# A change to a kernel

A Trainium2 kernel in raw Bass. Each change is traced through the code before it is run; then its result is given, and at the end why.

## The inputs

From the reference program:

~~~python
D_MODEL = 1024
BATCH = 1
SEQ = 256
DEPTH = 2
SSM_HEAD_DIM = 64
SSM_HEADS = 16
SSM_INNER = SSM_HEADS * SSM_HEAD_DIM
SSM_GROUPS = 2
SSM_STATE = 128
SSM_CHUNK = 64
GDN_HEADS = 8
GDN_HEAD_DIM = 128
GDN_INNER = GDN_HEADS * GDN_HEAD_DIM
GDN_CHUNK = 64
RWKV_HEAD_DIM = 64
RWKV_HEADS = 16
RWKV_INNER = RWKV_HEADS * RWKV_HEAD_DIM
RWKV_DECAY_LORA = 64
RWKV_ICLR_LORA = 64
RWKV_GATE_LORA = 128
RWKV_GN_EPS = 64e-5
CONV_K = 4
N_BRANCH = 3
FFN_DIM = 2816
N_EXPERTS = 8
TOP_K = 2
N_DENSE = (DEPTH + 1) // 2
N_MOE = DEPTH // 2
NORM_EPS = 1e-6
CONV_CH = SSM_INNER + 2 * SSM_GROUPS * SSM_STATE + 3 * GDN_INNER
RWKV_COLS = 3 * RWKV_INNER + RWKV_DECAY_LORA + RWKV_ICLR_LORA + RWKV_GATE_LORA
IN_SPLITS = (CONV_CH, SSM_INNER, SSM_HEADS, GDN_INNER, GDN_HEADS, GDN_HEADS, RWKV_COLS, N_BRANCH * D_MODEL)
N_IN = CONV_CH + SSM_INNER + SSM_HEADS + GDN_INNER + 2 * GDN_HEADS + RWKV_COLS + N_BRANCH * D_MODEL
kernel_name = 'hybrid_ssd_gdn_rwkv7_moe_trunk'
~~~

The reference program's inputs, by name, type and shape:

~~~text
x: float32 [1, 256, 1024]
attn_norm_w: float32 [2, 1024]
w_in: float32 [2, 1024, 13088]
conv_w: float32 [2, 4, 4608]
conv_b: float32 [2, 4608]
ssm_a_log: float32 [2, 16]
ssm_dt_bias: float32 [2, 16]
ssm_d: float32 [2, 16]
ssm_norm_w: float32 [2, 1024]
gdn_a_log: float32 [2, 8]
gdn_dt_bias: float32 [2, 8]
gdn_norm_w: float32 [2, 128]
rwkv_mu: float32 [2, 3328]
rwkv_w0: float32 [2, 1024]
rwkv_w2: float32 [2, 64, 1024]
rwkv_a0: float32 [2, 1024]
rwkv_a2: float32 [2, 64, 1024]
rwkv_g2: float32 [2, 128, 1024]
rwkv_k_k: float32 [2, 1024]
rwkv_k_a: float32 [2, 1024]
rwkv_r_k: float32 [2, 16, 64]
rwkv_ln_w: float32 [2, 1024]
rwkv_ln_b: float32 [2, 1024]
proj_ssm: float32 [2, 1024, 1024]
proj_gdn: float32 [2, 1024, 1024]
proj_rwkv: float32 [2, 1024, 1024]
w_out: float32 [2, 1024, 1024]
ffn_norm_w: float32 [2, 1024]
dense_w_gate: float32 [1, 1024, 2816]
dense_w_up: float32 [1, 1024, 2816]
dense_w_down: float32 [1, 2816, 1024]
moe_router: float32 [1, 1024, 8]
moe_w_gate: float32 [1, 8, 1024, 2816]
moe_w_up: float32 [1, 8, 1024, 2816]
moe_w_down: float32 [1, 8, 2816, 1024]
final_norm_w: float32 [1024]
~~~

## The kernel

This version passes the check below. Parts that the changes do not touch are left out, as marked.

~~~python
import math
from contextlib import ExitStack
import concourse.bass as bass
from concourse import mybir
F32 = mybir.dt.float32
F32R = mybir.dt.float32r
ALU = mybir.AluOpType
ACT = mybir.ActivationFunctionType
AX = mybir.AxisListType
P = 128
D_MODEL, SEQ, DEPTH = 1024, 256, 2
KT = D_MODEL // P
NT = SEQ // P
SSM_HEADS, SSM_P, SSM_GROUPS = 16, 64, 2
GDN_HEADS, GDN_D = 8, 128
RW_HEADS, RW_D, RW_CHUNK = 16, 64, 64
NCH = SEQ // RW_CHUNK
FFN, N_EXP = 2816, 8
FI = FFN // 256
EPS, GN_EPS = 1e-6, 64e-5
DECAY = -math.exp(-0.5)
CONV_COL, Z_COL, DT_COL = 0, 4608, 5632
ZG_COL, AB_COL, RW_COL = 5648, 6672, 6688
LORA_COL, GATE_COL = RW_COL + 3072, RW_COL + 3328
XS, BT_, CT_, QT, KTL, VT, ZT, ZGT, LT, RT, RKT, RVT, MIX_TILES = 0, 8, 10, 12, 20, 28, 36, 44, 52, 54, 62, 70, 78
SGW, AT, GT = QT, KTL, VT
N_CONV = 36
PCOL, _rows = {}, 0
for _name, _n in (("attn_norm_w", 8), ("ffn_norm_w", 8), ("rwkv_mu", 26), ("rwkv_w0", 8), ("rwkv_a0", 8),
                  ("rwkv_k_k", 8), ("rwkv_k_a", 8), ("rwkv_r_k", 8), ("rwkv_ln_w", 8), ("rwkv_ln_b", 8),
                  ("ssm_norm_w", 8), ("gdn_norm_w", 1)):
    PCOL[_name] = _rows
    _rows += _n
ROWS0 = _rows
PCOL["conv_b"], PCOL["conv_w0"], PCOL["conv_w1"], PCOL["final_norm_w"] = P, P + 36, P + 72, P + 108
ROWS1 = 116
PCOL["conv_w2"], PCOL["conv_w3"] = 2 * P, 2 * P + 36
ROWS2 = 72
LEVELS = (1, 2, 4, 8, 16, 32, 64)
class Steps:
    def __init__(self, sem, names, iters):
        assert len(set(names)) == len(names), names
        self.sem, self.names, self.iters, self.next = sem, list(names), iters, 0
    def at(self, it, name):
        return self.sem, it * len(self.names) + (self.names.index(name) + 1)
    def before(self, it):
        return self.sem, it * len(self.names)
    def step(self, name):
        assert self.names[self.next] == name, (self.names[self.next], name)
        self.next = (self.next + 1) % len(self.names)
        return self.sem
def inverse_steps(levels):
    pe, act, dve = ["x1t"], ["x1"], ["c1", "xt1"]
    for b in levels[1:]:
        pe += [f"p{b}", f"q{b}"]
        act += [f"p{b}"]
        dve += [f"c{b}"] + ([f"x{b}"] if b != levels[-1] else []) + [f"xt{b}"]
    return pe, act, dve
GDN_LEVELS, RW_LEVELS = LEVELS, LEVELS[:-1]
GDN_INV, RW_INV = inverse_steps(GDN_LEVELS), inverse_steps(RW_LEVELS)
NORM = dict(pe=["ss"], act=["sq", "ln", "rs", "hi"], dve=["var", "h", "lo"])
PHASES = {
# ... lines 63 to 93 left out
SMALL = 16 * 26
def trunk(nc, x, attn_norm_w, w_in, conv_w, conv_b, ssm_a_log, ssm_dt_bias, ssm_d, ssm_norm_w,
# ... lines 96 to 100 left out
    with ctx:
        def sb(name, shape, dt=F32):
            return ctx.enter_context(nc.sbuf_tensor(name, shape, dt))
        def sem(name):
            return ctx.enter_context(nc.semaphore(name))
        xres = sb("xres", [P, KT, SEQ])
        mix = sb("mix", [P, MIX_TILES, SEQ])
        h_hi, h_lo = sb("h_hi", [P, KT, SEQ], F32R), sb("h_lo", [P, KT, SEQ], F32R)
        y_hi, y_lo = sb("y_hi", [P, KT, SEQ], F32R), sb("y_lo", [P, KT, SEQ], F32R)
        w_raw = sb("w_raw", [P, 3, 2048])
        w_hi, w_lo = sb("w_hi", [P, 3, KT, P], F32R), sb("w_lo", [P, 3, KT, P], F32R)
        ident, ones, halves = sb("ident", [P, P]), sb("ones", [P, P]), sb("halves", [P, P])
        tri, tri64, stri64 = sb("tri", [P, 3, P]), sb("tri64", [P, P]), sb("stri64", [P, P])
        level = sb("level", [P, len(LEVELS), P])
        before = sb("before", [P, 8, 8])
        pcol = sb("pcol", [P, 3 * P])
        one_mu, one_ka = sb("one_mu", [P, 26]), sb("one_ka", [P, 8])
        dskip, dheads = sb("dskip", [P, 8]), sb("dheads", [P, SSM_HEADS])
        srow, scol = sb("srow", [P, SEQ]), sb("scol", [P, NT, P])
        wsm = sb("wsm", [P, KT, 96])
        egc, nbeta = sb("egc", [P, NT, 8]), sb("nbeta", [P, NT, 8])
        nha, credit = sb("nha", [96, 1]), sb("credit", [1, 3])
        hb, ha = sb("hb", [96, 1]), sb("ha", [96, 1])
        WORK = 6400
        work = sb("work", [P, WORK])
        def take(state, n, parts=P):
            a, state[0] = state[0], state[0] + n
            assert state[0] <= WORK, state
            return work[0:parts, a:a + n]
        def mtile(state, n):
            a, state[0] = state[0], state[0] + n
            assert state[0] <= QT, state
            return mix[:, a:a + n, :]
        bank = [ctx.enter_context(nc.psum_tensor(f"bank{i}", [P, 512], F32)) for i in range(8)]
        raw_in = [sem(f"raw_in{i}") for i in range(3)]
        hi_done, lo_done = sem("hi_done"), sem("lo_done")
        slot_free = sem("slot_free")
        bank_free = sem("bank_free")
        silu_done = sem("silu_done")
        act_ready = sem("act_ready")
        sg_done = sem("sg_done")
        down_free = sem("down_free")
        gate_done = sem("gate_done")
        y_split = sem("y_split")
        y_hi_done = sem("y_hi_done")
        small_in = sem("small_in")
        x_in, x_out, lora_in = sem("x_in"), sem("x_out"), sem("lora_in")
        link = sem("gate_products")
        conv_link, shift_link = sem("conv_taps"), sem("shift_first")
        ffn_link = sem("ffn_steps")
        pool_link = sem("const_steps")
        router_in = sem("router_in")
        s = {}
        for name, (iters, engines) in PHASES.items():
            s[name] = {e: Steps(sem(f"{name}_{e}"), names, iters) for e, names in engines.items() if names}
        def finished(eng, phase, layer):
            for st in s[phase].values():
                eng.wait_ge(st.sem, (layer + 1) * st.iters * len(st.names))
        IN_TILES, MERGE_TILES, OUT_TILES, FFN_TILES = 78, 48, 8, 6 * FI
        t_in, t_mrg, t_out, t_ffn, at = [], [], [], [], 0
        for layer in range(DEPTH):
            for starts, n in ((t_in, IN_TILES), (t_mrg, MERGE_TILES), (t_out, OUT_TILES),
                              (t_ffn, FFN_TILES * (1 if layer % 2 == 0 else N_EXP))):
                starts.append(at)
                at += n
        T_END = at
        b_in = [layer * (IN_TILES + MERGE_TILES + OUT_TILES) for layer in range(DEPTH)]
        b_mrg = [b + IN_TILES for b in b_in]
        b_out = [b + MERGE_TILES for b in b_mrg]
        f_it = [0, FI]
        s_in = [layer * 52 for layer in range(DEPTH)]
        def cols(w, c0):
            return w.rearrange("(k p) n -> p k n", p=P)[:, :, c0:c0 + 256] if isinstance(c0, int) \
                else w.rearrange("(k p) n -> p k n", p=P)[:, :, bass.ds(c0, 256)]
        def raw_view(base, kind):
            u = w_raw[:, (base // 2) % 3, :]
            if kind == "c":
                return u.rearrange("p (k n) -> p k n", n=256)[:, :, P * (base % 2):P * (base % 2) + P]
            return u.rearrange("p (j n c) -> p j n c", j=2, c=P)[:, base % 2]
        def ffn_kind(base, l):
            return "r" if base >= t_ffn[l] and (base - t_ffn[l]) % 6 >= 4 else "c"
        def v3(ap, c=P):
            return ap.rearrange("p (n c) -> p n c", c=c)
        def flat(ap):
            return ap.rearrange("p n c -> p (n c)")
# ... lines 186 to 232 left out
        def over(ap, n):
            return ap.rearrange("p (o c) -> p o c", o=1).broadcast_to([ap.shape[0], n, ap.shape[1]])
        block = ctx.enter_context(nc.Block())
        @block.sync
        def _(sp):
            def load(dst, src, arrived):
                sp.dma_start(dst, src).then_inc(arrived, 16)
            def unit(t, src, sub="c"):
                base, rest = t
                u = base // 2
                slot = w_raw[:, u % 3, :]
                if not isinstance(rest, int) or base + rest >= 6:
                    sp.wait_ge(lo_done, rest + (base - 4))
                load(slot.rearrange("p (k n) -> p k n", n=256 if sub == "c" else 1024), src, raw_in[u % 3])
# ... lines 247 to 273 left out
            for l in range(DEPTH):
                if l == 0:
                    sp.wait_ge(*s["setup"]["pool"].at(0, "const"))
                else:
                    sp.wait_ge(down_free, 1 + FI)
                assert 16 * parameters(l) == SMALL
                wi = w_in[l]
# ... lines 281 to 320 left out
            sp.wait_ge(*s["xout"]["dve"].at(0, "c1"))
            sp.dma_start(out[0].rearrange("(t p) d -> p t d", p=P),
                         work[:, 0:2048].rearrange("p (t d) -> p t d", t=NT)).then_inc(x_out, 16)
            sp.wait_ge(x_out, 16)
        @block.gpsimd
        def _(pool):
            st = s["setup"]["pool"]
            for t in (ident, level, before, wsm, hb, ha, srow):
                nc.gpsimd.memset(t[:], 0.0)
            for t in (ones, tri, halves):
                z = nc.gpsimd.memset(t[:], 1.0)
            z.then_inc(pool_link, 1)
            for c, (free, n) in enumerate(((slot_free, 3), (bank_free, 3), (down_free, 1))):
                nc.gpsimd.memset(credit[:, c:c + 1], 0.0).then_inc(free, n)
            pool.wait_ge(pool_link, 1)
            nc.gpsimd.affine_select(out=ident[:], in_=ident[:], compare_op=ALU.not_equal, fill=1.0, base=0,
                                    pattern=[[-1, P]], channel_multiplier=1)
            for n in (0, 2):
                nc.gpsimd.affine_select(out=tri[:, n, :], in_=tri[:, n, :], compare_op=ALU.is_ge, fill=0.0, base=0,
                                        pattern=[[1, P]], channel_multiplier=-1)
            nc.gpsimd.affine_select(out=halves[:, 0:64], in_=halves[:, 0:64], compare_op=ALU.is_ge, fill=0.0, base=63,
                                    pattern=[[0, 64]], channel_multiplier=-1)
            nc.gpsimd.affine_select(out=halves[:, 64:128], in_=halves[:, 64:128], compare_op=ALU.is_ge, fill=0.0,
                                    base=-64, pattern=[[0, 64]], channel_multiplier=1)
            for n, b in enumerate(LEVELS):
                v = level[:, n, :].rearrange("p (m two c) -> p m two c", two=2, c=b)[:, :, 1, :]
                one = nc.gpsimd.memset(v, 1.0)
            for e in range(1, 8):
                z = nc.gpsimd.memset(before[:, e, 0:e], 1.0)
            z.then_inc(pool_link, 1)
            pool.wait_ge(pool_link, 2)
            for n, b in enumerate(LEVELS):
                v = level[:, n, :].rearrange("p (m two c) -> p m two c", two=2, c=b)[:, :, 1, :]
# ... lines 354 to 356 left out
            z.then_inc(pool_link, 1)
            pool.wait_ge(pool_link, 3)
            for n, b in enumerate(LEVELS):
                v = level[:, n, :].rearrange("p (m two c) -> p m two c", two=2, c=b)[:, :, 1, :]
# ... lines 361 to 364 left out
            def split_lo(base, i, kind):
                pool.wait_ge(hi_done, i * 6 + (base + 1))
                nc.gpsimd.tensor_tensor(w_lo[:, base % 3], raw_view(base, kind), w_hi[:, base % 3].bitcast(F32),
                                        ALU.subtract).then_inc(lo_done, 1)
            for l in range(DEPTH):
# ... lines 370 to 372 left out
                for t in range(t_mrg[l], t_ffn[l]):
                    split_lo(t, 0, "c")
                with pool.Fori(0, FI * (1 if l % 2 == 0 else N_EXP)) as i:
                    for j in range(6):
                        split_lo(t_ffn[l] + j, i, "c" if j < 4 else "r")
        @block.scalar
        def _(act):
            def split_hi(base, i, kind):
                u = base // 2
                act.wait_ge(raw_in[u % 3], i * 16 + 16 * (u // 3 + 1))
                act.wait_ge(slot_free, i * 6 + (base + 1))
                nc.scalar.activation(w_hi[:, base % 3], raw_view(base, kind), ACT.Copy).then_inc(hi_done, 1)
            def norm(ph, l, split=True):
                st, it = s[ph], (l if ph != "normf" else 0)
                A, V, T = st["act"], st["dve"], st["pe"]
                nc.scalar.activation(nsq, xres[:], ACT.Square).then_inc(A.step("sq"), 1)
                act.wait_ge(*V.at(it, "var"))
                nc.scalar.activation(nl, nv, ACT.Ln).then_inc(A.step("ln"), 1)
                act.wait_ge(*A.at(it, "ln"))
                nc.scalar.activation(nr, nl, ACT.Exp, scale=-0.5).then_inc(A.step("rs"), 1)
                if split:
                    act.wait_ge(*V.at(it, "h"))
                    nc.scalar.activation(h_hi[:], hf, ACT.Copy).then_inc(A.step("hi"), 1)
            def inverse(st, it, levels, banks, x, pm):
                A, T = st["act"], st["pe"]
                act.wait_ge(*T.at(it, "x1t"))
                nc.scalar.activation(x, bank[banks[0]][:], ACT.Copy).then_inc(A.step("x1"), 1)
                for b in levels[1:]:
                    act.wait_ge(*T.at(it, f"p{b}"))
                    nc.scalar.activation(pm, bank[banks[0]][:], ACT.Copy).then_inc(A.step(f"p{b}"), 1)
            for l in range(DEPTH):
                if l == 0:
                    act.wait_ge(*s["xin"]["dve"].at(0, "c1"))
                else:
                    act.wait_ge(down_free, 1 + FI)
                norm("norm1", l)
                st, it = s["scal"], l
                A, V, T = st["act"], st["dve"], st["pe"]
                act.wait_ge(small_in, SMALL * (l + 1))
                nc.scalar.activation(nha[:], ha[:], ACT.Exp).then_inc(A.step("aexp"), 1)
                act.wait_ge(*V.at(it, "abs"))
                nc.scalar.activation(se, sab, ACT.Exp, scale=-1.0).then_inc(A.step("e"), 1)
# ... lines 415 to 420 left out
                def tile(base, i, silu):
                    split_hi(base + 2, i, ffn_kind(base + 2, l))
                    if silu is not None:
                        n = base - t_in[l]
                        act.wait_ge(bank_free, i * 6 + (3 + b_in[l] + n + 1))
                        nc.scalar.activation(mix[:, silu, :], mix[:, silu, :], ACT.Silu).then_inc(silu_done, 1)
                if l == 0:
                    split_hi(0, 0, "c")
                    split_hi(1, 0, "c")
                with act.Fori(0, N_CONV // 6) as i:
                    for j in range(6):
                        tile(t_in[l] + j, i, i * 6 + j)
                for j in range(18):
                    tile(t_in[l] + N_CONV + j, 0, ZT + j if j < 16 else None)
                with act.Fori(0, 4) as i:
                    for j in range(6):
                        tile(t_in[l] + N_CONV + 18 + j, i, None)
                st = s["ssd"]
                A, V, T = st["act"], st["dve"], st["pe"]
                with act.Fori(0, 8) as i:
                    it = i + 8 * l
                    act.wait_ge(*T.before(it))
                    act.wait_ge(*V.before(it))
                    act.wait_ge(silu_done, s_in[l] + 52)
                    nc.scalar.activation(d_x, mix[:, i, :], ACT.Copy).then_inc(A.step("fix"), 1)
                    act.wait_ge(*V.at(it, "diff"))
                    nc.scalar.activation(d_exp, d_diff, ACT.Exp).then_inc(A.step("exp"), 1)
                st = s["ssdn"]
                A, V, T = st["act"], st["dve"], st["pe"]
                finished(act, "ssd", l)
                for g in range(2):
                    it = 2 * l + g
                    act.wait_ge(*T.before(it))
                    nc.scalar.activation(v3(d_sq, 256), mix[:, ZT + 4 * g:ZT + 4 * g + 4, :], ACT.Square)\
                        .then_inc(A.step("sq"), 1)
# ... lines 456 to 460 left out
                A, V, T = st["act"], st["dve"], st["pe"]
                finished(act, "ssdn", l)
                with act.Fori(0, 4) as i:
                    it = i + 4 * l
                    act.wait_ge(*T.before(it))
                    act.wait_ge(*V.before(it))
                    nc.scalar.activation(v3(g_sq[:, 0:512], 256), mix[:, bass.ds(i * 2 + QT, 2), :], ACT.Square)
                    nc.scalar.activation(v3(g_sq[:, 512:1024], 256), mix[:, bass.ds(i * 2 + KTL, 2), :], ACT.Square)\
# ... lines 469 to 483 left out
                    nc.scalar.activation(g_v1, bank[5][:, 0:256], ACT.Copy).then_inc(A.step("v1"), 1)
                    act.wait_ge(*T.at(it, "o"))
                    nc.scalar.activation(flat(g_o), bank[4][:], ACT.Copy).then_inc(A.step("oc"), 1)
                    act.wait_ge(*A.at(it, "oc"))
                    nc.scalar.activation(g_osq, flat(g_o), ACT.Square).then_inc(A.step("osq"), 1)
                    act.wait_ge(*V.at(it, "oeps"))
                    nc.scalar.activation(g_ov, g_ov, ACT.Ln).then_inc(A.step("oln"), 1)
                    act.wait_ge(*A.at(it, "oln"))
                    nc.scalar.activation(g_ov, g_ov, ACT.Exp, scale=-0.5).then_inc(A.step("ors"), 1)
                st, it = s["lora"], l
                A, T = st["act"], st["pe"]
                finished(act, "gdn", l)
                nc.scalar.activation(mix[0:64, LT, :], mix[0:64, LT, :], ACT.Tanh)
                nc.scalar.activation(mix[:, LT + 1, :], mix[:, LT + 1, :], ACT.Sigmoid).then_inc(A.step("act"), 1)
                for i in range(8):
                    for x, b, dst, bias in (("w", 3, SGW, "rwkv_w0"), ("a", 4, AT, "rwkv_a0"), ("g", 5, GT, None)):
                        act.wait_ge(*T.at(it, f"{x}{i}"))
                        if bias:
                            z = nc.scalar.activation(mix[:, dst + i, :], bank[b][:, 0:256], ACT.Sigmoid,
                                                     bias=pcol[:, PCOL[bias] + i:PCOL[bias] + i + 1])
                        else:
                            z = nc.scalar.activation(mix[:, dst + i, :], bank[b][:, 0:256], ACT.Copy)
                        z.then_inc(A.step(f"{x}{i}"), 1)
                st = s["rw"]
                A, V, T = st["act"], st["dve"], st["pe"]
                finished(act, "lora", l)
                with act.Fori(0, 8) as i:
                    it = i + 8 * l
                    act.wait_ge(*T.before(it))
                    act.wait_ge(*V.at(it, "kk0"))
                    nc.scalar.activation(r_sq, r_kk, ACT.Square).then_inc(A.step("sq"), 1)
                    act.wait_ge(*V.at(it, "p0"))
                    nc.scalar.activation(r_e1, r_pc, ACT.Exp)
                    nc.scalar.activation(r_e2, r_pc, ACT.Exp, scale=-1.0)
                    nc.scalar.activation(r_e0, r_p0, ACT.Exp)
                    nc.scalar.activation(r_ec, r_c4, ACT.Exp).then_inc(A.step("e"), 1)
                    act.wait_ge(*V.at(it, "eps"))
                    nc.scalar.activation(r_rs, r_rs, ACT.Ln).then_inc(A.step("ln"), 1)
                    act.wait_ge(*A.at(it, "ln"))
# ... lines 523 to 552 left out
                for b in range(4):
                    src = mix[:, y_of[b]:y_of[b] + 8, :] if b < 3 else merged
                    if b > 0:
                        act.wait_ge(slot_free, 3 + t_mrg[l] + 16 * b)
                    if b == 3:
                        act.wait_ge(bank_free, 3 + b_out[l])
                    nc.scalar.activation(y_hi[:], src, ACT.Copy).then_inc(y_hi_done, 1)
                    if b == 3:
# ... lines 561 to 563 left out
                    for n in range(4):
                        for j in range(4):
                            t = t_mrg[l] + 16 * b + 4 * n + j
                            split_hi(t + 2, 0, "c")
                            if j >= 2:
                                k = b_mrg[l] + 16 * b + 4 * n + j - 2
                                act.wait_ge(bank_free, 3 + k + 1)
                                nc.scalar.activation(gate_sb[:, j - 2, :], gate_sb[:, j - 2, :], ACT.Sigmoid)\
                                    .then_inc(gate_done, 1)
                act.wait_ge(bank_free, 3 + b_out[l] + OUT_TILES)
                norm("norm2", l)
                if l % 2 == 1:
                    act.wait_ge(*s["route"]["dve"].at(l // 2, "d"))
                    nc.scalar.activation(q_e, q_d, ACT.Exp).then_inc(s["route"]["act"].step("e"), 1)
                def ffn(i, last=False):
                    it = i + f_it[l]
                    for j in range(6):
                        if not (last and j >= 4):
                            split_hi(t_ffn[l] + j + 2, i, ffn_kind(t_ffn[l] + j + 2, l) if j < 4 else "c")
                        if j in (2, 3):
                            k = j - 2
                            act.wait_ge(slot_free, i * 6 + (3 + t_ffn[l] + j - 2 + 1))
                            act.wait_ge(act_ready, it * 2)
                            nc.scalar.activation(f_sg[:, k, :], bank[k][:, 0:256], ACT.Silu).then_inc(sg_done, 1)
                n = FI * (1 if l % 2 == 0 else N_EXP)
                with act.Fori(0, n - 1) as i:
                    ffn(i)
                ffn(n - 1, last=(l == DEPTH - 1))
            act.wait_ge(down_free, 1 + FI + FI * N_EXP)
            norm("normf", 0, split=False)
        @block.tensor
        def _(pe):
            def product(dst, base, i, hi, lo, free=None, own=0, start=True):
                pe.wait_ge(lo_done, i * 6 + (base + 1))
                if free is not None:
                    pe.wait_ge(bank_free, free)
                for k in range(KT):
                    wh, wl = w_hi[:, base % 3, k, :], w_lo[:, base % 3, k, :]
                    nc.tensor.matmul(dst, wh, hi[:, k, :], start=(k == 0), stop=False)
                    nc.tensor.matmul(dst, wh, lo[:, k, :], start=False, stop=False)
                    z = nc.tensor.matmul(dst, wl, hi[:, k, :], start=False, stop=(k == KT - 1))
                z.then_inc(slot_free, 1)
            def mm(dst, lhsT, rhs, start=True, stop=True, **kw):
                return nc.tensor.matmul(dst, lhsT, rhs, start=start, stop=stop, **kw)
            def tr(dst, src):
                n = src.shape[0]
                return nc.tensor.transpose(dst, src, ident[0:n, 0:n])
            def norm(ph, l):
                st, it = s[ph], (l if ph != "normf" else 0)
                pe.wait_ge(*st["act"].at(it, "sq"))
                for k in range(KT):
                    z = mm(bank[3][:, 0:256], ones[:], nsq[:, k, :], start=(k == 0), stop=(k == KT - 1))
                z.then_inc(st["pe"].step("ss"), 1)
            def inverse(st, it, levels, banks, c, x, xt, pm):
                A, V, T = st["act"], st["dve"], st["pe"]
# ... lines 619 to 637 left out
            T = s["xin"]["pe"]
            pe.wait_ge(*s["setup"]["pool"].at(0, "const"))
            pe.wait_ge(x_in, 16)
            for t in range(NT):
# ... lines 642 to 644 left out
            for l in range(DEPTH):
# ... lines 646 to 651 left out
                A, V, T = st["act"], st["dve"], st["pe"]
# ... lines 653 to 668 left out
                pe.wait_ge(silu_done, s_in[l] + 52)
                pe.wait_ge(bank_free, 3 + b_in[l] + IN_TILES)
                pe.wait_ge(*s["scal"]["dve"].at(l, "tc"))
                for g in range(2):
# ... lines 673 to 677 left out
                A, V, T = st["act"], st["dve"], st["pe"]
                with pe.Fori(0, 8) as i:
                    it = i + 8 * l
                    pe.wait_ge(*V.before(it))
                    pe.wait_ge(*V.at(it, "sel"))
                    mm(bank[3][:], ones[:], d_sel).then_inc(T.step("rows"), 1)
# ... lines 684 to 695 left out
                for g in range(2):
                    it = 2 * l + g
                    pe.wait_ge(*st["act"].at(it, "sq"))
                    pe.wait_ge(*st["dve"].before(it))
                    for k in range(4):
                        z = mm(bank[6][:, 0:256], ones[:], d_sq[:, 256 * k:256 * k + 256], start=(k == 0), stop=(k == 3))
                    z.then_inc(st["pe"].step("ss"), 1)
                st = s["gdn"]
                A, V, T = st["act"], st["dve"], st["pe"]
                finished(pe, "ssdn", l)
                with pe.Fori(0, 4) as i:
                    it = i + 4 * l
                    pe.wait_ge(*V.before(it))
                    pe.wait_ge(*A.at(it, "sq"))
                    mm(bank[3][:], ones[:], g_sq[:, 0:512])
# ... lines 711 to 757 left out
                A, T = st["act"], st["pe"]
# ... lines 759 to 769 left out
                A, V, T = st["act"], st["dve"], st["pe"]
                finished(pe, "lora", l)
                with pe.Fori(0, 8) as i:
                    it = i + 8 * l
                    pe.wait_ge(*V.before(it))
                    pe.wait_ge(*A.at(it, "sq"))
                    mm(bank[3][:, 0:256], halves[:], r_sq).then_inc(T.step("ss"), 1)
# ... lines 777 to 800 left out
                    for c in range(NCH):
                        t, o = c // 2, 64 * (c % 2)
                        if c > 0:
                            pe.wait_ge(*V.at(it, f"sb{c - 1}"))
                            mm(bank[4][:, P * t + o:P * t + o + 64], r_sb[:, c % 2, :], r_rt[:, P * t + o:P * t + o + 64],
                               start=(c == 1), stop=False, skip_group_check=True)
# ... lines 807 to 846 left out
                if l % 2 == 1:
                    st, it = s["route"], l // 2
                    A, V, T = st["act"], st["dve"], st["pe"]
                    pe.wait_ge(*s["norm2"]["dve"].at(l, "h"))
                    pe.wait_ge(*st["dve"].before(it))
                    pe.wait_ge(router_in, 16 * (it + 1))
                    for t in range(NT):
# ... lines 854 to 863 left out
                        z = mm(bank[4 + e // 2][:, 256 * (e % 2):256 * (e % 2) + 256], ones[0:8, :], q_sel[:, e, :])
                    z.then_inc(T.step("rows"), 1)
                    pe.wait_ge(*V.at(it, "cb"))
                pe.wait_ge(*s["norm2"]["dve"].at(l, "lo"))
                pe.wait_ge(bank_free, 3 + b_out[l] + OUT_TILES)
                with pe.Fori(0, FI * (1 if l % 2 == 0 else N_EXP)) as i:
                    it = i + f_it[l]
                    for j in range(4):
                        product(bank[j][:, 0:256], t_ffn[l] + j, i, h_hi, h_lo)
                    for j in range(2):
                        base = t_ffn[l] + 4 + j
                        pe.wait_ge(lo_done, i * 6 + (base + 1))
                        pe.wait_ge(act_ready, it * 2 + (j + 1))
                        if j == 0:
                            pe.wait_ge(down_free, it + 1)
                        for k in range(KT):
                            dst = bank[4 + k // 2][:, 256 * (k % 2):256 * (k % 2) + 256]
                            wh, wl = w_hi[:, base % 3, k, :], w_lo[:, base % 3, k, :]
                            mm(dst, wh, y_hi[:, j, :], start=(j == 0 and k % 2 == 0), stop=False, skip_group_check=True)
                            mm(dst, wh, y_lo[:, j, :], start=False, stop=False, skip_group_check=True)
                            z = mm(dst, wl, y_hi[:, j, :], start=False, stop=(j == 1), skip_group_check=True)
                        z.then_inc(slot_free, 1)
            norm("normf", 0)
            T = s["xout"]["pe"]
            pe.wait_ge(*s["normf"]["dve"].at(0, "h"))
# ... lines 889 to 893 left out
        def _(dve):
            v = nc.vector
            def column(name, n=0):
                return pcol[:, bass.ds(n + PCOL[name], 1)] if not isinstance(n, int) \
                    else pcol[:, PCOL[name] + n:PCOL[name] + n + 1]
            def norm(ph, l, weight):
                st, it = s[ph], (l if ph != "normf" else 0)
                A, V, T = st["act"], st["dve"], st["pe"]
                dve.wait_ge(*T.at(it, "ss"))
                v.tensor_scalar(nv, bank[3][:, 0:256], 1.0 / D_MODEL, EPS, ALU.mult, ALU.add).then_inc(V.step("var"), 1)
                dve.wait_ge(*A.at(it, "rs"))
                for k in range(KT):
                    z = v.scalar_tensor_tensor(out=hf[:, k, :], in0=xres[:, k, :], scalar=column(weight, k), in1=nr,
                                               op0=ALU.mult, op1=ALU.mult)
                z.then_inc(V.step("h"), 1)
                if ph != "normf":
                    dve.wait_ge(*A.at(it, "hi"))
                    v.tensor_tensor(h_lo[:], hf, h_hi[:].bitcast(F32), ALU.subtract).then_inc(V.step("lo"), 1)
            def inverse(st, it, levels, banks, mt, c, x, xt):
                A, V, T = st["act"], st["dve"], st["pe"]
# ... lines 914 to 926 left out
            V, T = s["xin"]["dve"], s["xin"]["pe"]
# ... lines 928 to 933 left out
            for l in range(DEPTH):
                V, T = s["setup"]["dve"], s["setup"]["pe"]
# ... lines 936 to 949 left out
                A, V, T = st["act"], st["dve"], st["pe"]
                dve.wait_ge(*A.at(it, "aexp"))
                v.tensor_scalar(nha[:], nha[:], -1.0, None, ALU.mult).then_inc(V.step("neg"), 1)
                dve.wait_ge(*T.at(it, "mm"))
                v.tensor_scalar(sxb, bank[4][0:96, 0:256], hb[:, 0:1], None, ALU.add).then_inc(V.step("xb"), 1)
# ... lines 955 to 960 left out
                dve.wait_ge(*V.at(it, "sp"))
                v.tensor_scalar(sad, ssp, nha[:, 0:1], None, ALU.mult).then_inc(V.step("ad"), 1)
                v.tensor_tensor(sd, sxb, ssp, ALU.subtract).then_inc(V.step("d"), 1)
                dve.wait_ge(*V.at(it, "ad"))
# ... lines 965 to 976 left out
                def conv(j, i):
                    n = i * 6 + j
                    src, dst = bank[(b_in[l] + j) % 3][:, 0:256], mix[:, n, :]
                    dve.wait_ge(slot_free, i * 6 + (3 + t_in[l] + j + 1))
                    z = v.tensor_scalar(dst, src, column("conv_w3", n), column("conv_b", n), ALU.mult, ALU.add)
                    z.then_inc(conv_link, 1)
                    for k in (1, 2, 3):
                        dve.wait_ge(conv_link, i * 18 + (l * 3 * N_CONV + 3 * j + k))
                        z = v.scalar_tensor_tensor(out=mix[:, n, k:], in0=src[:, 0:SEQ - k],
                                                   scalar=column(f"conv_w{3 - k}", n), in1=mix[:, n, k:],
                                                   op0=ALU.mult, op1=ALU.add)
                        z.then_inc(conv_link if k < 3 else bank_free, 1)
                def shift(j, i, base, n, dst):
                    src = bank[(b_in[l] + base + j) % 3][:, 0:256]
                    dve.wait_ge(slot_free, i * 6 + (3 + t_in[l] + base + j + 1))
                    v.tensor_scalar(mix[:, dst, :], src, one_mu[:, bass.ds(n, 1)], None, ALU.mult)\
                        .then_inc(shift_link, 1)
                    dve.wait_ge(shift_link, (n - 24 + 1 if isinstance(n, int) else n + 3) + 26 * l)
                    v.scalar_tensor_tensor(out=mix[:, dst, 1:], in0=src[:, 0:SEQ - 1], scalar=column("rwkv_mu", n),
                                           in1=mix[:, dst, 1:], op0=ALU.mult, op1=ALU.add).then_inc(bank_free, 1)
                dve.wait_ge(*T.at(it, "tr"))
                dve.wait_ge(*V.at(it, "sp"))
# ... lines 999 to 1002 left out
                for j in range(16):
                    n = N_CONV + j
                    dve.wait_ge(slot_free, 3 + t_in[l] + n + 1)
                    v.tensor_copy(mix[:, ZT + j, :], bank[(b_in[l] + n) % 3][:, 0:256]).then_inc(bank_free, 1)
                for j in range(2):
                    shift(j, 0, N_CONV + 16, 24 + j, LT + j)
# ... lines 1009 to 1016 left out
                A, V, T = st["act"], st["dve"], st["pe"]
                finished(dve, "ssdg", l)
                for g in range(2):
                    with dve.Fori(0, 4) as i:
                        n = i + 4 * g
                        it = n + 8 * l
                        dve.wait_ge(*T.before(it))
                        dve.wait_ge(*V.before(it))
                        for h in range(2):
                            z = v.tensor_scalar(d_sel[:, 256 * h:256 * h + 256], srow[:],
# ... lines 1027 to 1053 left out
                A, V, T = st["act"], st["dve"], st["pe"]
                for g in range(2):
                    it = 2 * l + g
                    dve.wait_ge(*T.at(it, "ss"))
                    dve.wait_ge(*V.before(it))
                    v.tensor_scalar(d_v, bank[6][:, 0:256], 1.0 / 512, EPS, ALU.mult, ALU.add)\
                        .then_inc(V.step("var"), 1)
# ... lines 1061 to 1068 left out
                A, V, T = st["act"], st["dve"], st["pe"]
                finished(dve, "ssdn", l)
                with dve.Fori(0, 4) as i:
                    it = i + 4 * l
                    dve.wait_ge(*T.before(it))
                    dve.wait_ge(*A.before(it))
                    dve.wait_ge(*V.before(it))
                    for r, o in ((32, 0), (64, 512)):
                        for h in range(2):
# ... lines 1078 to 1134 left out
                A, V, T = st["act"], st["dve"], st["pe"]
                finished(dve, "lora", l)
                with dve.Fori(0, 8) as i:
                    it = i + 8 * l
                    dve.wait_ge(*T.before(it))
                    dve.wait_ge(*A.before(it))
                    dve.wait_ge(*V.before(it))
                    v.tensor_scalar(r_lw, mix[:, i + SGW, :], DECAY, None, ALU.mult).then_inc(V.step("lw"), 1)
                    v.tensor_scalar(r_kk, mix[:, i + RKT, :], column("rwkv_k_k", i), None, ALU.mult)\
# ... lines 1144 to 1188 left out
                    for c in range(NCH - 1):
# ... lines 1190 to 1194 left out
                        else:
# ... lines 1196 to 1199 left out
                            v.scalar_tensor_tensor(out=new, in0=r_sb[:, c % 2, :], scalar=e, in1=new,
                                                   op0=ALU.mult, op1=ALU.add).then_inc(V.step(f"sb{c}"), 1)
                        dve.wait_ge(*T.at(it, f"r{c + 1}"))
                        v.tensor_tensor(r_r, r_av[:, (c + 1) // 2, :], bank[5][:, 0:128], ALU.add)\
# ... lines 1204 to 1220 left out
                for b in range(4):
# ... lines 1222 to 1224 left out
                    if b == 3:
                        for j in range(OUT_TILES):
                            dve.wait_ge(slot_free, 3 + t_out[l] + j + 1)
                            v.tensor_tensor(xres[:, j, :], xres[:, j, :], bank[(b_out[l] + j) % 3][:, 0:256], ALU.add)\
                                .then_inc(bank_free, 1)
                        break
                    for n in range(4):
                        for j in range(4):
                            k = 16 * b + 4 * n + j
                            src = bank[(b_mrg[l] + k) % 3][:, 0:256]
                            dve.wait_ge(slot_free, 3 + t_mrg[l] + k + 1)
                            if j < 2:
                                if k >= 4:
                                    dve.wait_ge(bank_free, 3 + b_mrg[l] + k - 2 + 1)
                                v.tensor_copy(gate_sb[:, j, :], src).then_inc(bank_free, 1)
                                continue
                            m = merged[:, 2 * n + j - 2, :]
                            dve.wait_ge(gate_done, 24 * l + 8 * b + 2 * n + j - 1)
                            if b == 0:
                                v.tensor_tensor(m, gate_sb[:, j - 2, :], src, ALU.mult).then_inc(bank_free, 1)
                            else:
                                dve.wait_ge(bank_free, 3 + b_mrg[l] + k - 16 + 1)
                                products += 1
                                v.tensor_tensor(prod_sb[:, j - 2, :], gate_sb[:, j - 2, :], src, ALU.mult)\
                                    .then_inc(link, 1)
                                dve.wait_ge(link, products)
                                v.tensor_tensor(m, m, prod_sb[:, j - 2, :], ALU.add).then_inc(bank_free, 1)
                norm("norm2", l, "ffn_norm_w")
                if l % 2 == 1:
                    st, it = s["route"], l // 2
                    A, V, T = st["act"], st["dve"], st["pe"]
# ... lines 1256 to 1295 left out
                    for q in range(4):
                        z = v.tensor_copy(cb[:, 2 * q:2 * q + 2, :], v3(bank[4 + q][:], 256))
                    z.then_inc(V.step("cb"), 1)
                    dve.wait_ge(*V.at(it, "cb"))
                experts = 1 if l % 2 == 0 else N_EXP
                with dve.Fori(0, experts) as e:
                    with dve.Fori(0, FI) as i:
                        n = e * FI + i
                        it = n + f_it[l]
                        for j in range(2):
                            dve.wait_ge(sg_done, it * 2 + (j + 1))
                            dve.wait_ge(slot_free, n * 6 + (3 + t_ffn[l] + 2 + j + 1))
                            dve.wait_ge(act_ready, it * 2 + j)
                            v.tensor_tensor(f_act[:, j, :], f_sg[:, j, :], bank[2 + j][:, 0:256], ALU.mult)\
                                .then_inc(ffn_link, 1)
                            dve.wait_ge(ffn_link, it * 6 + (3 * j + 1))
                            if experts > 1:
                                z = v.tensor_tensor(f_act[:, j, :], f_act[:, j, :], cb[:, e, :], ALU.mult)
                            else:
                                z = v.tensor_copy(f_act[:, j, :], f_act[:, j, :])
                            z.then_inc(ffn_link, 1)
                            dve.wait_ge(ffn_link, it * 6 + (3 * j + 2))
                            if j == 0:
                                dve.wait_ge(slot_free, n * 6 + (3 + t_ffn[l]))
                            v.tensor_copy(y_hi[:, j, :], f_act[:, j, :]).then_inc(ffn_link, 1)
                            dve.wait_ge(ffn_link, it * 6 + (3 * j + 3))
                            v.tensor_tensor(y_lo[:, j, :], f_act[:, j, :], y_hi[:, j, :].bitcast(F32), ALU.subtract)\
                                .then_inc(act_ready, 1)
                        dve.wait_ge(slot_free, n * 6 + (3 + t_ffn[l] + 6))
                        dve.wait_ge(down_free, it + 1)
                        for q in range(4):
                            z = v.tensor_tensor(flat(xres[:, 2 * q:2 * q + 2, :]), flat(xres[:, 2 * q:2 * q + 2, :]),
                                                bank[4 + q][:], ALU.add)
                        z.then_inc(down_free, 1)
                dve.wait_ge(down_free, 1 + f_it[l] + FI * experts)
            norm("normf", 0, "final_norm_w")
            V, T = s["xout"]["dve"], s["xout"]["pe"]
# ... lines 1333 to 1337 left out
_INS = ['x', 'attn_norm_w', 'w_in', 'conv_w', 'conv_b', 'ssm_a_log', 'ssm_dt_bias', 'ssm_d', 'ssm_norm_w',
# ... lines 1339 to 1342 left out
def kernel(**inputs):
# ... lines 1344 to 1349 left out
    for name in _INS:
        a = _np.ascontiguousarray(inputs[name])
        arrays[f"in_{name}_dram"] = a
        args.append(nc.dram_tensor(f"in_{name}_dram", a.shape, _mybir.dt.from_np(a.dtype), kind="ExternalInput").ap())
    args.append(nc.dram_tensor("out_0_dram", (1, SEQ, D_MODEL), F32, kind="ExternalOutput").ap())
# ... lines 1355 to 1358 left out
~~~

## The check

Each version is built for the chip and then run in the instruction-level simulator with its race detector on. The run must end, and the outputs must be finite and agree with the reference within bounds. A version can fail by a data race, a semaphore race, a deadlock, NaN or inf, wrong values, a read of memory that it has not written, or a refusal by the build. The simulator fills memory that was never written with NaN and refuses most reads of bytes that still belong to an earlier tile.

## Change 1, to the kernel above

~~~diff
--- before.py
+++ after.py
@@ -18,6 +18,7 @@
 FFN, N_EXP = 2816, 8
 FI = FFN // 256
 EPS, GN_EPS = 1e-6, 64e-5
+LN_EXP_SET = 6
 DECAY = -math.exp(-0.5)
 CONV_COL, Z_COL, DT_COL = 0, 4608, 5632
 ZG_COL, AB_COL, RW_COL = 5648, 6672, 6688
@@ -42,9 +43,9 @@
         assert len(set(names)) == len(names), names
         self.sem, self.names, self.iters, self.next = sem, list(names), iters, 0
     def at(self, it, name):
-        return self.sem, it * len(self.names) + (self.names.index(name) + 1)
+        return self.sem, it * len(self.names) + (self.names.index(name) + 2)
     def before(self, it):
-        return self.sem, it * len(self.names)
+        return self.sem, it * len(self.names) + 1
     def step(self, name):
         assert self.names[self.next] == name, (self.names[self.next], name)
         self.next = (self.next + 1) % len(self.names)
@@ -119,7 +120,7 @@
         srow, scol = sb("srow", [P, SEQ]), sb("scol", [P, NT, P])
         wsm = sb("wsm", [P, KT, 96])
         egc, nbeta = sb("egc", [P, NT, 8]), sb("nbeta", [P, NT, 8])
-        nha, credit = sb("nha", [96, 1]), sb("credit", [1, 3])
+        nha, credit = sb("nha", [96, 1]), sb("credit", [1, 4])
         hb, ha = sb("hb", [96, 1]), sb("ha", [96, 1])
         WORK = 6400
         work = sb("work", [P, WORK])
@@ -155,7 +156,7 @@
             s[name] = {e: Steps(sem(f"{name}_{e}"), names, iters) for e, names in engines.items() if names}
         def finished(eng, phase, layer):
             for st in s[phase].values():
-                eng.wait_ge(st.sem, (layer + 1) * st.iters * len(st.names))
+                eng.wait_ge(*st.before((layer + 1) * st.iters))
         IN_TILES, MERGE_TILES, OUT_TILES, FFN_TILES = 78, 48, 8, 6 * FI
         t_in, t_mrg, t_out, t_ffn, at = [], [], [], [], 0
         for layer in range(DEPTH):
@@ -330,6 +331,9 @@
             for t in (ones, tri, halves):
                 z = nc.gpsimd.memset(t[:], 1.0)
             z.then_inc(pool_link, 1)
+            for steps in s.values():
+                for st_ in steps.values():
+                    pool.sem_inc(st_.sem, 1)
             for c, (free, n) in enumerate(((slot_free, 3), (bank_free, 3), (down_free, 1))):
                 nc.gpsimd.memset(credit[:, c:c + 1], 0.0).then_inc(free, n)
             pool.wait_ge(pool_link, 1)
@@ -382,9 +386,14 @@
                 act.wait_ge(raw_in[u % 3], i * 16 + 16 * (u // 3 + 1))
                 act.wait_ge(slot_free, i * 6 + (base + 1))
                 nc.scalar.activation(w_hi[:, base % 3], raw_view(base, kind), ACT.Copy).then_inc(hi_done, 1)
+            def load_ln_exp():
+                act.add_instruction(mybir.InstLoadActFuncSet(
+                    name=nc.get_next_instruction_name(), act_func_set_id=LN_EXP_SET,
+                    engine=mybir.EngineType.Activation, ins=[], outs=[]))
             def norm(ph, l, split=True):
                 st, it = s[ph], (l if ph != "normf" else 0)
                 A, V, T = st["act"], st["dve"], st["pe"]
+                load_ln_exp()
                 nc.scalar.activation(nsq, xres[:], ACT.Square).then_inc(A.step("sq"), 1)
                 act.wait_ge(*V.at(it, "var"))
                 nc.scalar.activation(nl, nv, ACT.Ln).then_inc(A.step("ln"), 1)
@@ -437,6 +446,7 @@
                         tile(t_in[l] + N_CONV + 18 + j, i, None)
                 st = s["ssd"]
                 A, V, T = st["act"], st["dve"], st["pe"]
+                load_ln_exp()
                 with act.Fori(0, 8) as i:
                     it = i + 8 * l
                     act.wait_ge(*T.before(it))
@@ -493,8 +503,8 @@
                 st, it = s["lora"], l
                 A, T = st["act"], st["pe"]
                 finished(act, "gdn", l)
-                nc.scalar.activation(mix[0:64, LT, :], mix[0:64, LT, :], ACT.Tanh)
-                nc.scalar.activation(mix[:, LT + 1, :], mix[:, LT + 1, :], ACT.Sigmoid).then_inc(A.step("act"), 1)
+                nc.scalar.activation(mix[:, LT + 1, :], mix[:, LT + 1, :], ACT.Sigmoid)
+                nc.scalar.activation(mix[0:64, LT, :], mix[0:64, LT, :], ACT.Tanh).then_inc(A.step("act"), 1)
                 for i in range(8):
                     for x, b, dst, bias in (("w", 3, SGW, "rwkv_w0"), ("a", 4, AT, "rwkv_a0"), ("g", 5, GT, None)):
                         act.wait_ge(*T.at(it, f"{x}{i}"))
@@ -507,6 +517,7 @@
                 st = s["rw"]
                 A, V, T = st["act"], st["dve"], st["pe"]
                 finished(act, "lora", l)
+                load_ln_exp()
                 with act.Fori(0, 8) as i:
                     it = i + 8 * l
                     act.wait_ge(*T.before(it))
@@ -583,7 +594,7 @@
                         if j in (2, 3):
                             k = j - 2
                             act.wait_ge(slot_free, i * 6 + (3 + t_ffn[l] + j - 2 + 1))
-                            act.wait_ge(act_ready, it * 2)
+                            act.wait_ge(act_ready, it * 2 + 2)
                             nc.scalar.activation(f_sg[:, k, :], bank[k][:, 0:256], ACT.Silu).then_inc(sg_done, 1)
                 n = FI * (1 if l % 2 == 0 else N_EXP)
                 with act.Fori(0, n - 1) as i:
@@ -873,7 +884,7 @@
                     for j in range(2):
                         base = t_ffn[l] + 4 + j
                         pe.wait_ge(lo_done, i * 6 + (base + 1))
-                        pe.wait_ge(act_ready, it * 2 + (j + 1))
+                        pe.wait_ge(act_ready, it * 2 + (2 + j + 1))
                         if j == 0:
                             pe.wait_ge(down_free, it + 1)
                         for k in range(KT):
@@ -1305,7 +1316,7 @@
                         for j in range(2):
                             dve.wait_ge(sg_done, it * 2 + (j + 1))
                             dve.wait_ge(slot_free, n * 6 + (3 + t_ffn[l] + 2 + j + 1))
-                            dve.wait_ge(act_ready, it * 2 + j)
+                            dve.wait_ge(act_ready, it * 2 + (2 + j))
                             v.tensor_tensor(f_act[:, j, :], f_sg[:, j, :], bank[2 + j][:, 0:256], ALU.mult)\
                                 .then_inc(ffn_link, 1)
                             dve.wait_ge(ffn_link, it * 6 + (3 * j + 1))
~~~

### Trace

1. The diff, hunk by hunk.
 - `LN_EXP_SET = 6`: a new constant.
 - `Steps.at` returns offset +2 instead of +1; `before` returns `it * len(names) + 1`. This touches every phase semaphore.
 - `credit` grows from `[1, 3]` to `[1, 4]`, one more fp32 column on partition 0.
 - `finished` waits through `st.before((layer + 1) * st.iters)`.
 - Pool: a loop over `s` does `pool.sem_inc(st_.sem, 1)` for each phase semaphore.
 - Scalar: helper `load_ln_exp`, called in `norm`, before the ssd loop and before the rw loop.
 - Lora: Sigmoid on `mix[:, LT + 1]` now precedes Tanh on `mix[0:64, LT]`; the increment moves to Tanh.
 - `act_ready` waits: ACT `it * 2` becomes `it * 2 + 2`; PE `it * 2 + (j + 1)` becomes `it * 2 + (2 + j + 1)`; DVE `it * 2 + j` becomes `it * 2 + (2 + j)`.

2. Phase counts. Does every wait value move with the one extra increment? For `norm1`, ACT has four names (`sq`, `ln`, `rs`, `hi`). Trip 0: `at(0, "sq")` is 0 + 0 + 2 = 2, met by one Pool credit and one step. Trip 1: `at(1, "sq")` is 4 + 2 = 6, met by 1 + 4 + 1. The last step of trip 1, `at(1, "hi")`, is 4 + 3 + 2 = 9, equal to 1 + 8. For a loop phase with 8 trips, `before(0)` is 1, so the credit alone opens it, and `before(5)` is 5 names-lengths plus 1. `finished` for layer 0 asks `iters * len + 1`, which is all steps plus the credit. The printed arithmetic agrees.

3. Order of the new Pool increments. Could an engine's step land before the credit and let a wait pass on a different set of increments? PE begins with `pe.wait_ge(*s["setup"]["pool"].at(0, "const"))`, and ACT begins with `act.wait_ge(*s["xin"]["dve"].at(0, "c1"))`, which depends on the PE's work. SP's parameter loads also wait on `const`. The `sem_inc` loop stands before `pool.wait_ge(pool_link, 1)` on Pool's own program, and the constants are finished only after that wait and the two later ones. The opening lines of the DVE are left out, but its `xin` phase has a PE side that waits for `const`. No printed phase step precedes the credits.

4. `load_ln_exp`. It places an activation-table load with no operands in ACT's stream and touches no memory or semaphore. The Trainium skill's ScalarE page says that a function missing from the active set gives wrong results without a fault, and that a compiler pass normally puts loads before the activations that need them. It names a set holding both exp and ln, but gives it no number, so the id 6 cannot be confirmed there. Around the calls, `norm` uses Square, Ln, Exp and Copy; the ssd loop uses Copy and Exp. This stays an open minor risk and not a shown fault.

5. The lora swap. The two activations write different rows of `mix`: tile 52 (partitions 0 to 63) and tile 53. Neither reads the other. The increment sits on the second instruction, as before; the Trainium skill's PSUM page describes the ScalarE queue as strict FIFO, so the earlier Sigmoid is ahead of the Tanh that signals. One `act` step is still made per layer, so the count holds.

6. `act_ready` producers. The printed lines that raise it are in the FFN loop of the DVE: `v.tensor_tensor(y_lo[:, j, :], ...).then_inc(act_ready, 1)`, two per trip. In the old code it begins at 0: ACT trip 0 waits for 0, DVE waits for 0 then 1, PE for 1 then 2. The new waits are all higher by 2, so they need an initial credit of 2. Does the Pool supply it? Its credit loop reads `enumerate(((slot_free, 3), (bank_free, 3), (down_free, 1)))`: three entries, columns 0 to 2. The fourth column of `credit` is allocated but never written, and `act_ready` is not among the entries. It is not a member of `s` either, being made by `act_ready = sem("act_ready")`, so the `sem_inc` loop does not reach it.

7. Running the first FFN trip, layer 0, `it = 0`, `f_it[0] = 0`.
 - ACT does the splits for j = 0, 1 and 2, then at j = 2 passes `slot_free` when the PE has done `product` 0, and meets `act.wait_ge(act_ready, 2)`. The value is 0. The Silu that would give `sg_done` its first increment stands behind that wait.
 - DVE at j = 0 meets `dve.wait_ge(sg_done, 1)`. The value is 0, and `sg_done` is raised only by the Silu. Even past it, `dve.wait_ge(act_ready, 2)` would need two increments which the DVE itself makes later.
 - PE may finish its four products as far as splits allow, and then needs `act_ready >= 3` before the first down matmul.
 ACT waits for the DVE and the DVE for ACT. No other engine raises either semaphore in the printed lines.

8. Could increments in an earlier phase have left `act_ready` at 2? Layer 0's FFN is the first use in the printed code. Had unseen lines raised it by 2, the old ACT wait `it * 2` on trip 1 would have been met before that trip's predecessor's writes; the old constants match a start at 0. A middle trip (`it = 5`, needing 12 against 10 made) and the last FFN trip of layer 1 (`it = 98`, needing 198 against 196) have the same shortfall of 2, so no trip could pass.

9. Weighing. The phase credits and the lora swap close; the table id remains unconfirmed. The missing credit on `act_ready` stops the kernel at the first FFN trip on every schedule, since the waits are cyclic and independent of timing. The forecast is a deadlock with ACT at `act_ready >= 2` and the DVE at `sg_done >= 1`.

Verdict before the run: it deadlocks (chance of passing: 3 in 100).

### Result

The version deadlocked.

~~~text
DeadlockException: Deadlock detected!
simulate(): machine quiescent with 7 timeline(s) still parked — deadlock:
  Core 0: ACT waits for DVE, DVE waits for ACT.
  The program has branches, so an instruction said to be still to come may never run.
  Core 0: ACT is stuck at I-1806 (Activation, kernel.py:598): act_ready (Sem108) is 0 and must be >= 2. DVE I-9463 (TensorTensor, kernel.py:1333) would add 1, but comes 9 instructions after I-11587, where DVE is stuck; 3 more instructions would add to it.
  Core 0: DVE is stuck at I-11587 (FusedRegOps, just before kernel.py:1320): sg_done (Sem109) is 0 and must be >= 1. ACT I-1806 (Activation, kernel.py:598) would add 1, but ACT is stuck at it; 7 more instructions would add to it.
  Core 0: PL is stuck at I-762 (TensorTensor, kernel.py:371): hi_done (Sem103) is 139 and must be >= 140. ACT I-1787 (Activation, kernel.py:388) adds 1 on each pass of its loop, and ACT is stuck in that loop at I-1806; 107 more instructions would add to it.
  Core 0: SP is stuck at I-11404 (FusedRegOps, just before kernel.py:240): lo_done (Sem104) is 139 and must be >= 140. PL I-742 (TensorTensor, kernel.py:371) adds 1 on each pass of its loop, and PL is stuck in that loop at I-762; 73 more instructions would add to it.
  Core 0: PE is stuck at I-5153 (RegisterAlu, just before kernel.py:618): act_ready (Sem108) is 0 and must be >= 3. DVE I-9463 (TensorTensor, kernel.py:1333) would add 1, but comes 9 instructions after I-11587, where DVE is stuck; 3 more instructions would add to it.
~~~

## Trying a fix

Steps 6 and 7 found this fault: act_ready (Sem108) is 0 where ACT must see 2 and PE 3, and DVE stays at sg_done (Sem109), 0 against 1. The repair must supply 2 credits; the unused fourth column of credit shows where the change meant them to be.

~~~diff
--- before.py
+++ after.py
@@ -335,5 +335,5 @@
                 for st_ in steps.values():
                     pool.sem_inc(st_.sem, 1)
-            for c, (free, n) in enumerate(((slot_free, 3), (bank_free, 3), (down_free, 1))):
+            for c, (free, n) in enumerate(((slot_free, 3), (bank_free, 3), (down_free, 1), (act_ready, 2))):
                 nc.gpsimd.memset(credit[:, c:c + 1], 0.0).then_inc(free, n)
             pool.wait_ge(pool_link, 1)
~~~

With 2 credits, ACT's first wait for 2 passes, both Silus raise sg_done, DVE passes 2 and 3, and PE passes 3 and 4; each later trip adds 2 to both sides. The memset writes column 3 of the widened credit, so no bytes overlap. The credit lands long before the first FFN trip. What remains is the unconfirmed table id 6 and whether the race detector orders the plain Pool increments on the phase semaphores, though the run already passed all earlier phases. Chance of passing: 88 in 100.

The patched version passed the check.

The patched version passed, so two credits satisfy the `act_ready` waits in both layers; it was not run on a chip. The patch cures the fault and gives up neither an overlap nor a part of the change. "The repair must supply 2 credits" is too strong: taking the printed `act_ready` waits back to their values from 0 would also fit the count, at the price of that part. No second place needs mending in the printed lines.

## Why change 1 failed

A wait whose missing increments all stand behind that same wait never ends. The code itself decides this: the raised constants ask for increments that the first FFN trip can only make afterwards. Before the change ACT waited for `it * 2`, which is 0 on trip 0, so a semaphore that starts at 0 opened the loop without a credit. The Trainium skill's page on debugging hangs names unsatisfiable semaphore waits as a cause of kernel hangs, so a chip would hang too (not run).

The trace in hindsight. The forecast of the trace was right, and step 6 decided it. Step 7's cycle matches the message. Its loose "as far as splits allow" resolves exactly: ACT had split five FFN tiles, 134 + 5 = 139, so the PE could finish four products and stop at its own `act_ready` wait. Step 8's figures recount correctly: 12 against 10, and 198 against 196.

Step 2 takes the names of `norm1` from `NORM`, because the phase table is left out, and step 3 infers the DVE's opening order from unprinted lines. The patched version keeps the phase credits, the lora swap and set id 6, and the check found no fault in them together; what id 6 loads on a chip was not run.

To carry over. When a change adds an offset to semaphore waits, match each semaphore to the initial increments that supply that offset, including those made outside the common table; a credit buffer wider than its list of credits is a sign of a missing one.
